# Start-up of the memory projection: the first two weight slabs and memory chunks loaded, split and multiplied in single-k steps

A Trainium2 kernel in raw Bass, reviewed for correctness before it was run.

## The reference

~~~python
import jax, jax.numpy as jnp
from jax import lax
import numpy as np
D_MODEL = 2048
BATCH = 1
SEQ = 512
DEPTH = 2
CHUNK = 64
N_MEM = 256
N_A_LAYERS = DEPTH // 2
N_B_LAYERS = DEPTH - N_A_LAYERS
D_RNN = 3 * D_MODEL // 4
RNN_BLOCK = 128
N_RNN_BLOCKS = D_RNN // RNN_BLOCK
CONV_WIDTH = 4
LRU_C = 8.0
SB_HEAD_DIM = 128
D_SB = 3 * D_MODEL // 4
N_SB_HEADS = D_SB // SB_HEAD_DIM
N_MEM_HEADS = 4
MEM_HEAD_DIM = 128
D_MEM = N_MEM_HEADS * MEM_HEAD_DIM
D_MIX = D_RNN + D_MEM
Q_BLOCK = 128
EPS = 1e-6
kernel_name = "yoco_rglru_stickbreaking_memory_trunk"
def rms_norm(x, g):
    xf = x.astype(jnp.float32)
    y = xf * lax.rsqrt(jnp.mean(xf * xf, axis=-1, keepdims=True) + EPS)
    return (y * g.astype(jnp.float32)).astype(x.dtype)
def memory_attention(q, mem_k, mem_v):
    b, t, _ = q.shape
    qh = q.reshape(b, t, N_MEM_HEADS, MEM_HEAD_DIM)
    kh = mem_k.reshape(b, N_MEM, N_MEM_HEADS, MEM_HEAD_DIM)
    vh = mem_v.reshape(b, N_MEM, N_MEM_HEADS, MEM_HEAD_DIM)
    s = jnp.einsum('bthd,bmhd->bhtm', qh, kh).astype(jnp.float32) * (MEM_HEAD_DIM ** -0.5)
    p = jax.nn.softmax(s, axis=-1).astype(vh.dtype)
    o = jnp.einsum('bhtm,bmhd->bthd', p, vh)
    return o.reshape(b, t, D_MEM)
def causal_depthwise_conv(x, w, bias):
    y = lax.conv_general_dilated(
        x, w[:, None, :], window_strides=(1,), padding=[(CONV_WIDTH - 1, 0)],
        dimension_numbers=('NWC', 'WIO', 'NWC'), feature_group_count=x.shape[-1])
    return y + bias
def rg_lru(x, w_r, b_r, w_i, b_i, lam):
    b, t, _ = x.shape
    xb = x.reshape(b, t, N_RNN_BLOCKS, RNN_BLOCK)
    r = jax.nn.sigmoid(jnp.einsum('btnc,ncd->btnd', xb, w_r).reshape(b, t, D_RNN) + b_r)
    i = jax.nn.sigmoid(jnp.einsum('btnc,ncd->btnd', xb, w_i).reshape(b, t, D_RNN) + b_i)
    log_a = (-LRU_C * jax.nn.softplus(-lam.astype(jnp.float32))) * r.astype(jnp.float32)
    a = jnp.exp(log_a)
    u = jnp.sqrt(-jnp.expm1(2.0 * log_a)) * (i * x).astype(jnp.float32)
    def combine(left, right):
        a1, h1 = left
        a2, h2 = right
        return a1 * a2, a2 * h1 + h2
    _, h = lax.associative_scan(combine, (a, u), axis=1)
    return h.astype(x.dtype)
def stick_breaking_attention(q, k, v):
    b, t, _ = q.shape
    n_blk = t // Q_BLOCK
    qh = q.reshape(b, n_blk, Q_BLOCK, N_SB_HEADS, SB_HEAD_DIM).transpose(1, 0, 3, 2, 4)
    kh = k.reshape(b, t, N_SB_HEADS, SB_HEAD_DIM).transpose(0, 2, 1, 3)
    vh = v.reshape(b, t, N_SB_HEADS, SB_HEAD_DIM).transpose(0, 2, 1, 3)
    key_pos = jnp.arange(t)
    scale = SB_HEAD_DIM ** -0.5
    def one_block(args):
        q_blk, blk = args
        q_pos = blk * Q_BLOCK + jnp.arange(Q_BLOCK)
        mask = key_pos[None, :] < q_pos[:, None]
        z = jnp.einsum('bhqd,bhkd->bhqk', q_blk, kh).astype(jnp.float32) * scale
        log_beta = jax.nn.log_sigmoid(z)
        log_keep = jnp.where(mask, jax.nn.log_sigmoid(-z), 0.0)
        later = lax.cumsum(log_keep, axis=3, reverse=True) - log_keep
        w = jnp.where(mask, jnp.exp(log_beta + later), 0.0)
        return jnp.einsum('bhqk,bhkd->bhqd', w.astype(vh.dtype), vh)
    o = lax.map(one_block, (qh, jnp.arange(n_blk)))
    return o.transpose(1, 0, 3, 2, 4).reshape(b, t, D_SB)
def layer_a(h, g_norm, w_in, conv_w, conv_b, w_r, b_r, w_i, b_i, lam, w_out, mem_k, mem_v):
    u = rms_norm(h, g_norm)
    proj = u @ w_in
    x_rnn, g_rnn, q_mem, g_mem = jnp.split(proj, [D_RNN, 2 * D_RNN, 2 * D_RNN + D_MEM], axis=-1)
    x_rnn = causal_depthwise_conv(x_rnn, conv_w, conv_b)
    y_rnn = rg_lru(x_rnn, w_r, b_r, w_i, b_i, lam) * jax.nn.silu(g_rnn)
    y_mem = memory_attention(q_mem, mem_k, mem_v) * jax.nn.silu(g_mem)
    return h + jnp.concatenate([y_rnn, y_mem], axis=-1) @ w_out
def layer_b(h, g_norm, w_in, w_out, k_sb, v_sb, mem_k, mem_v):
    u = rms_norm(h, g_norm)
    proj = u @ w_in
    q_sb, g_sb, q_mem, g_mem = jnp.split(proj, [D_SB, 2 * D_SB, 2 * D_SB + D_MEM], axis=-1)
    y_sb = stick_breaking_attention(q_sb, k_sb, v_sb) * jax.nn.silu(g_sb)
    y_mem = memory_attention(q_mem, mem_k, mem_v) * jax.nn.silu(g_mem)
    return h + jnp.concatenate([y_sb, y_mem], axis=-1) @ w_out
def setup_inputs(seed: int = 0) -> dict:
    key = jax.random.key(seed)
    ks = jax.random.split(key, 24)
    f32 = jnp.float32
    def normal(k, shape, scale):
        return jax.random.normal(k, shape, f32) * scale
    def gain(k, shape):
        return 1.0 + 0.02 * jax.random.normal(k, shape, f32)
    a_pow = jax.random.uniform(ks[13], (N_A_LAYERS, D_RNN), f32, 0.9, 0.999)
    s = a_pow ** (1.0 / LRU_C)
    lru_lambda = jnp.log(s) - jnp.log1p(-s)
    return {
        "x": normal(ks[0], (BATCH, SEQ, D_MODEL), 1.0),
        "mem": normal(ks[1], (BATCH, N_MEM, D_MODEL), 1.0),
        "mem_norm": gain(ks[2], (D_MODEL,)),
        "w_mem_kv": normal(ks[3], (DEPTH, D_MODEL, 2 * D_MEM), D_MODEL ** -0.5),
        "norm_a": gain(ks[4], (N_A_LAYERS, D_MODEL)),
        "w_in_a": normal(ks[5], (N_A_LAYERS, D_MODEL, 2 * D_RNN + 2 * D_MEM), D_MODEL ** -0.5),
        "conv_w": normal(ks[6], (N_A_LAYERS, CONV_WIDTH, D_RNN), CONV_WIDTH ** -0.5),
        "conv_b": normal(ks[7], (N_A_LAYERS, D_RNN), 0.01),
        "w_rec_gate": normal(ks[8], (N_A_LAYERS, N_RNN_BLOCKS, RNN_BLOCK, RNN_BLOCK), RNN_BLOCK ** -0.5),
        "b_rec_gate": normal(ks[9], (N_A_LAYERS, D_RNN), 0.01),
        "w_in_gate": normal(ks[10], (N_A_LAYERS, N_RNN_BLOCKS, RNN_BLOCK, RNN_BLOCK), RNN_BLOCK ** -0.5),
        "b_in_gate": normal(ks[11], (N_A_LAYERS, D_RNN), 0.01),
        "lru_lambda": lru_lambda,
        "w_out_a": normal(ks[12], (N_A_LAYERS, D_MIX, D_MODEL), D_MIX ** -0.5),
        "kv_norm": gain(ks[14], (D_MODEL,)),
        "w_kv": normal(ks[15], (D_MODEL, 2 * D_SB), D_MODEL ** -0.5),
        "norm_b": gain(ks[16], (N_B_LAYERS, D_MODEL)),
        "w_in_b": normal(ks[17], (N_B_LAYERS, D_MODEL, 2 * D_SB + 2 * D_MEM), D_MODEL ** -0.5),
        "w_out_b": normal(ks[18], (N_B_LAYERS, D_SB + D_MEM, D_MODEL), (D_SB + D_MEM) ** -0.5),
        "final_norm": gain(ks[19], (D_MODEL,)),
    }
def reference(x, mem, mem_norm, w_mem_kv, norm_a, w_in_a, conv_w, conv_b, w_rec_gate, b_rec_gate,
              w_in_gate, b_in_gate, lru_lambda, w_out_a, kv_norm, w_kv, norm_b, w_in_b, w_out_b,
              final_norm):
    mem_n = rms_norm(mem, mem_norm)
    h = x
    k_sb = None
    v_sb = None
    for layer in range(DEPTH):
        mem_k, mem_v = jnp.split(mem_n @ w_mem_kv[layer], 2, axis=-1)
        if layer < N_A_LAYERS:
            h = layer_a(h, norm_a[layer], w_in_a[layer], conv_w[layer], conv_b[layer],
                        w_rec_gate[layer], b_rec_gate[layer], w_in_gate[layer], b_in_gate[layer],
                        lru_lambda[layer], w_out_a[layer], mem_k, mem_v)
            if layer == N_A_LAYERS - 1:
                k_sb, v_sb = jnp.split(rms_norm(h, kv_norm) @ w_kv, 2, axis=-1)
        else:
            j = layer - N_A_LAYERS
            h = layer_b(h, norm_b[j], w_in_b[j], w_out_b[j], k_sb, v_sb, mem_k, mem_v)
    return rms_norm(h, final_norm)
_drawn_inputs = setup_inputs
def setup_inputs(seed=0):
    import zlib
    import numpy as np
    out = dict(_drawn_inputs(seed))
    spreads = {}
    factors = {'mem_norm': 8.0,
     'norm_a': 6.601,
     'b_rec_gate': 8.0,
     'b_in_gate': 8.0,
     'kv_norm': 8.0,
     'norm_b': 8.0,
     'final_norm': 2.916}
    for name, (base, spread) in spreads.items():
        noise = np.random.default_rng([zlib.crc32(name.encode()), seed]).standard_normal(out[name].shape)
        drawn = base * np.exp(spread * noise) if base else spread * noise
        out[name] = __import__('jax').numpy.asarray(drawn.astype(out[name].dtype))
    for name, factor in factors.items():
        out[name] = (out[name] * factor).astype(out[name].dtype)
    return out
~~~

## The kernel before

This version passed the check below.

Parts that the change does not touch are left out, as marked.

~~~python
from contextlib import ExitStack
import concourse.bass as bass
from concourse import mybir
P = 128
T = 512
D = 2048
NK = D // P
KS = 4
C = 512
NT = T // P
M = 256
NMB = M // P
DR = 3 * D // 4
NB = DR // P
NPAIR = NB // 4
MH = 4
EPS = 1e-6
LRU_C = 8.0
SCALE = float(P) ** -0.5
CONV = 4
G_MEM = 0
G_A = 4
G_OUTA = 12
G_KV = 12
G_B = 15
G_OUTB = 23
N_PROJ = 28
U_PROJ = (4 * G_OUTA, 4 * G_OUTB + N_PROJ)
HALF = T // 2
KQ = NK // 2
LAST = ({"p1": 1, "p7": 3, "p2": 6, "p4": 7, "p5": 9, "p6": 11, "p3": 13},
        {"p5": 15, "p7": 17, "p1": 19, "p6": 21, "p3": 23, "p2": 25, "p4": 27},
        {"p5": 15, "p6": 17, "p3": 19, "p1": 21, "p2": 23, "p7": 25, "p4": 27})
RAW = [(0, 1, 0, 1, 3, 4)[u] if u < 6 else (2, 3, 0, 1)[(u - 6) % 4] for u in range(N_PROJ)]
VC = DR // 2
PRODUCTS = (("p1", 0), ("p2", 2), ("p3", 1), ("p5", 0), ("p4", 3), ("p6", 2), ("p7", 3))
V_TILES = KQ * len(PRODUCTS)
SUM_SLABS = (3, 4, 6, 7, 9, 10)
F_MEM, F_X = 0, 4
H_UNITS = ((0, 0), (0, 1), (1, 0), (1, 1), (3, 0), (2, 0), (3, 1), (2, 1))
WT_WIDTH = (512, 512, 256)
Z_ORDER = ((1, 3, 0), (0, 2, 384), (2, 2, 0), (3, 1, 0))
F32 = mybir.dt.float32
F32R = mybir.dt.float32r
ALU = mybir.AluOpType
ACT = mybir.ActivationFunctionType
AX_X = mybir.AxisListType.X
# ... lines 48 to 68 left out
def trunk(nc, x, x_t, mem, mem_t, gain_cols, chan_cols, w_mem_kv, w_in_a, w_rec_gate, w_in_gate,
# ... lines 70 to 75 left out
    y_dram = nc.dram_tensor("y_scratch", [NK, P, T], F32, kind="Internal").ap()
    y2_dram = nc.dram_tensor("y2_scratch", [NK, P, T], F32, kind="Internal").ap()
    h_dram = nc.dram_tensor("h_scratch", [T, D], F32, kind="Internal").ap()
    h_v = h_dram.rearrange("(t p) n -> p t n", p=P)
    sums_dram = nc.dram_tensor("weight_sums", [4, 4, KQ * P, C], F32, kind="Internal").ap()
# ... lines 81 to 85 left out
    ht_dram = nc.dram_tensor("ht_scratch", [NK, P, T], F32, kind="Internal").ap()
    v_sums = nc.dram_tensor("value_sums", [KQ * P, 4 * VC], F32, kind="Internal").ap()
# ... lines 88 to 94 left out
    kv_dram = nc.dram_tensor("kv_scratch", [NB, P, 4, T], F32, kind="Internal").ap()
    with ExitStack() as ctx:
        def sb(name, shape, dt=F32):
            return ctx.enter_context(nc.sbuf_tensor(name, shape, dt))
        def sem(name):
            return ctx.enter_context(nc.semaphore(name))
# ... lines 101 to 114 left out
        XR = 4 * (T + 4)
# ... lines 116 to 228 left out
        main = ctx.enter_context(nc.psum_tensor("main", [P, 4, C], F32))
        aux = ctx.enter_context(nc.psum_tensor("aux", [P, 4, C], F32))
# ... lines 231 to 350 left out
        def _(sp):
            extra = [0]
            def load_slab(G, j, src, rows=None):
                sp.wait_ge(lo_ready, 4 * (4 * G + j - 1 + extra[0]))
                sp.dma_start(w_raw[:, j % 2, :, :],
                             src[C * j:C * (j + 1), :].rearrange("(k p) n -> p k n", p=P)
                             ).then_inc(w_loaded[j % 2], 16)
            def load_fill(f, src):
                sp.wait_ge(fill_lo, 4 * (f - 1))
# ... lines 360 to 362 left out
                    for j in range(4):
                        load_slab(G, j, w[:, bass.ds(col, C)])
                for j in range(4):
                    if G0 == G_B and j < 2:
                        sp.wait_ge(v_lo, (V_TILES - 2, V_TILES)[j])
                    load_slab(G0, j, w[:, 0:C])
                    if G0 == G_A and j == 0:
                        load_fill(F_X + 3, x_tv[3])
                    if G0 == G_A and j < 2:
                        sp.dma_start(x_nat[:, 2 + j, :], x_v[:, 2 + j, :]).then_inc(nat_loaded[1], 16)
                with sp.Fori(0, NPAIR - 1) as i:
                    group(2 * i + (G0 + 1), C * i + DR)
                    group(2 * i + (G0 + 2), C * i + C)
                for q in range(2 * NPAIR - 1, 2 * NPAIR + 2):
                    group(G0 + q, in_column(q))
            w_0 = w_mem_kv[0, 0:C, 0:C].rearrange("(k p) n -> p k n", p=P)
            w_1 = w_mem_kv[0, C:2 * C, 0:C].rearrange("(k p) n -> p k n", p=P)
            w_2 = w_mem_kv[0, 2 * C:3 * C, 0:C].rearrange("(k p) n -> p k n", p=P)
            def load_mem(c):
                sp.dma_start(m_raw[c], mem_t[c, :, NK:]).then_inc(m_loaded[c], 16)
            sp.dma_start(w_raw[:, 0, 0, :], w_0[:, 0, :]).then_inc(w_first[0], 16)
            sp.dma_start(m_raw[0][:, M:2 * M], mem_t[0, :, NK + M:NK + 2 * M]).then_inc(f_first[1], 16)
            sp.dma_start(w_raw[:, 0, 1, :], w_0[:, 1, :]).then_inc(w_first[1], 16)
            sp.dma_start(m_raw[0][:, 2 * M:], mem_t[0, :, NK + 2 * M:]).then_inc(m_loaded[0], 16)
            sp.dma_start(w_raw[:, 0, 2, :], w_0[:, 2, :]).then_inc(w_first[2], 16)
            sp.dma_start(w_raw[:, 0, 3, :], w_0[:, 3, :]).then_inc(w_loaded[0], 16)
            load_mem(1)
            sp.dma_start(w_raw[:, 1, 0:2, :], w_1[:, 0:2, :]).then_inc(w_second, 16)
            sp.dma_start(w_raw[:, 1, 2:4, :], w_1[:, 2:4, :]).then_inc(w_loaded[1], 16)
            load_mem(2)
            sp.dma_start(four(1), w_2).then_inc(w_third, 16)
            load_mem(3)
            for m in range(4):
                for j in range(4):
                    if 4 * m + j >= 3:
                        load_slab(m, j, w_mem_kv[m // 2, :, C * (m % 2):C * (m % 2) + C])
                    if m == 0 and j == 3:
                        sp.dma_start(chan[:], chan_cols).then_inc(chan_loaded, 16)
                    if 4 * m + j in (3, 4):
                        t = 4 * m + j - 3
                        sp.dma_start(mem_nat[:, t, :], mem_v[:, t, :]).then_inc(m_loaded[t], 16)
                    if m in (1, 2) and j == 2:
                        load_fill(F_X + m - 1, x_tv[m - 1])
                    if m == 3 and j == 0:
                        load_fill(F_X + 2, x_tv[2])
                    if m == 3 and j in (1, 3):
                        sp.dma_start(x_nat[:, j // 2, :], x_v[:, j // 2, :]).then_inc(nat_loaded[0], 16)
            load_in(wa, G_A)
            def load_proj(s, u):
                b11, _, b21, b22, t1, t2, t3, t4 = weights(s, u // 14)
# ... lines 413 to 420 left out
                elif u < 4:
                    sp.wait_ge(lo_ready, 4 * (U_PROJ[s] + u - 1))
                elif u >= 7:
                    sp.wait_ge(lo_ready, 4 * (U_PROJ[s] + u - (2 if u == 7 else 3)))
                sp.dma_start(proj_raw[RAW[u]], w[C * c:C * (c + 1), :].rearrange("(k p) n -> p k n", p=P)
                             ).then_inc(proj_loaded[RAW[u]], 16)
# ... lines 427 to 460 left out
            def load_value(n):
                if n in (1, 2):
                    sp.wait_ge(lo_ready, 4 * (4 * (G_KV + 2) + 3 + extra[0]))
                elif n in (3, 4, 5):
                    sp.wait_ge(lo_ready, 4 * (4 * (G_KV + 2) + 4 + extra[0]))
                elif n:
                    sp.wait_ge(v_lo, n - 4)
# ... lines 468 to 487 left out
        def _(pool):
# ... lines 489 to 500 left out
            def move(n, dst, src, op):
                for r in range(4):
                    rows = slice(2 * P * r, 2 * P * r + 2 * P)
                    pool.dma_start(dst[rows], src[rows], accum_op=op).then_inc(sums_made[n], 16)
            def store_ht(c):
                pool.wait_ge(h_raw, (2, 4, 8, 7)[c])
# ... lines 507 to 520 left out
            def store_value(m):
                pool.wait_ge(vo_lo, 2 * m + 2)
                for r in range(2):
                    for t in range(2):
                        at = P * (2 * (m // 2) + t)
                        pool.dma_start(kv_dram[6 * (m % 2):6 * (m % 2) + 6, :, 2 + r, at:at + P].rearrange("h p d -> p h d"),
                                       v_out[m][r][:, t, :].rearrange("p (h d) -> p h d", h=6).bitcast(F32)
                                       ).then_inc(v_stored[m], 16)
            pool.wait_ge(sumsq_ready, NMB + NT)
            for n in range(4):
                b11, b12, b21, b22, t1, t2, t3, t4 = weights(n // 2, n % 2)
# ... lines 532 to 544 left out
                move(n, t1, b11, ALU.bypass)
                move(n, t3, b12, ALU.bypass)
                pool.wait_ge(sums_made[n], 16 * 8)
                move(n, t1, b12, ALU.add)
                move(n, t3, b22, ALU.add)
                pool.wait_ge(sums_made[n], 16 * 16)
                move(n, t2, t1, ALU.bypass)
                pool.wait_ge(sums_made[n], 16 * 20)
                move(n, t2, b22, ALU.add)
                pool.wait_ge(sums_made[n], 16 * 24)
                move(n, t4, t2, ALU.bypass)
                pool.wait_ge(sums_made[n], 16 * 28)
                move(n, t4, b21, ALU.add)
        @blk.scalar
        def _(act):
            extra = [0]
            def split(G, j, gain=None):
                raw = w_raw[:, j % 2]
                if isinstance(G, int) and 4 * G + j == 1:
                    act.wait_ge(w_second, 16)
                else:
                    act.wait_ge(slab_done, 4 * G + j - 1 + extra[0])
                    if isinstance(G, int) and 4 * G + j == 2:
                        raw = four(1)
                        act.wait_ge(w_third, 16)
                    else:
                        act.wait_ge(w_loaded[j % 2], 16 * (2 * G + j // 2 + j % 2))
                if gain is None:
                    for k in (0, 2):
                        nc.scalar.activation(w_hi[:, j % 2, k:k + 2, :], raw[:, k:k + 2, :], ACT.Copy
                                             ).then_inc(hi_ready, 2)
                    return
                for k in range(KS):
                    s = gain[:, KS * j + k:KS * j + k + 1]
                    if isinstance(G, int) and 4 * G + j == 1 and k == 2:
                        act.wait_ge(w_loaded[1], 16)
                    nc.scalar.activation(w_hi[:, j % 2, k, :], raw[:, k, :], ACT.Copy, scale=s
                                         ).then_inc(hi_ready, 1)
            def split_next(G, j, gain=None, next_gain=None):
                if j < 3:
                    split(G, j + 1, gain)
                else:
                    split(G + 1, 0, next_gain)
            def h_fill(q):
                ks, banks = h_unit(q)
                act.wait_ge(h_tr, q + 1)
                if q == 0:
                    act.wait_ge(a_lo, 16)
                if q == 2:
                    act.wait_ge(h_squares, 4)
                if q == 4:
                    act.wait_ge(a_lo, 20)
                c, second = H_UNITS[q]
                raw = h_raw_at[c][:, 2 * second:2 * second + 2, :]
                nc.scalar.activation(raw, banks, ACT.Copy).then_inc(h_raw, 1)
                act.wait_ge(h_raw, q + 1)
                act.wait_ge(slab_done, U_PROJ[0] + (20 if q < 4 else N_PROJ))
                for k in range(2):
                    kk = ks.start + k
                    nc.scalar.activation(act_hi[:, kk, :], raw[:, k, :], ACT.Copy, scale=g_kv[:, kk:kk + 1]
                                         ).then_inc(h_hi, 1)
            def fill_mem(c):
                act.wait_ge(m_loaded[c], 16)
                nc.scalar.activation(memt_hi[:, 4 * c:4 * c + 4, :], m_tiles[c], ACT.Copy).then_inc(fill_hi, 4)
            def fill_x(c, freed=None):
                f = F_X + c
                act.wait_ge(f_loaded[f % 2], 16 * (f // 2 - 1))
                if freed is not None:
                    act.wait_ge(slab_done, freed)
                nc.scalar.activation(act_hi[:, 4 * c:4 * c + 4, :], f_raw[:, f % 2], ACT.Copy).then_inc(fill_hi, 4)
            def squares_of(rows, t):
                for c in range(4):
                    last = nc.scalar.activation(four(0)[:, c, :], rows[:, t, C * c:C * c + C], ACT.Square,
                                                accum_out=ss[:, t, c:c + 1])
                last.then_inc(sumsq_ready, 1)
            def proj_split(s, u):
                act.wait_ge(slab_done, U_PROJ[s] + u - 1)
                act.wait_ge(proj_loaded[RAW[u]], 16 * raw_loads(s, u))
                for k in (0, 2):
                    nc.scalar.activation(w_hi[:, u % 2, k:k + 2, :], proj_raw[RAW[u]][:, k:k + 2, :], ACT.Copy
                                         ).then_inc(hi_ready, 2)
            def y_split(src, slot, h):
                ks, tok = place(slot, h)
                nc.scalar.activation(act_hi[:, ks, tok], src, ACT.Copy).then_inc(a_hi, 1)
            def y_quad(src, slot):
                for h in range(2):
                    y_split(src[:, 4 * h:4 * h + 4, :], slot, h)
            def root(n, k=4):
                act.wait_ge(ms_ready, n)
                nc.scalar.activation(rms[:, 0:k], ms[:, 0:k], ACT.Sqrt).then_inc(rms_ready, 1)
            def keys_out(L):
                act.wait_ge(kmt_done, L + 1)
                for n in range(2):
                    last = nc.scalar.activation(km[:, L, 2 * n:2 * n + 2, :],
                                                aux[:, n, :].rearrange("p (a m) -> p a m", a=2), ACT.Copy)
                last.then_inc(kmt_read, 1)
            act.dma_start(m_first[0], mem_t[0, :, 0:NK + M]).then_inc(f_first[0], 16)
            act.dma_start(gains[:], gain_cols).then_inc(gains_loaded, 16)
            act.wait_ge(const_step, 1)
            nc.scalar.activation(nmx[:], ones[:, 0:4], ACT.Square)
            act.wait_ge(f_first[0], 16)
            for k in range(KS):
                if k:
                    act.wait_ge(f_first[1] if k == 1 else m_loaded[0], 16)
                    nc.scalar.activation(memt_hi[:, k, :], m_tiles[0][:, k, :], ACT.Copy
                                         ).then_inc(fill_hi, 2 if k == 1 else 1)
                act.wait_ge(w_first[k] if k < 3 else w_loaded[0], 16)
                nc.scalar.activation(w_hi[:, 0, k, :], w_raw[:, 0, k, :], ACT.Copy, scale=g_first[:, k:k + 1]
                                     ).then_inc(hi_ready, 1)
            act.wait_ge(gains_loaded, 16)
            for m in range(4):
                for j in range(4):
                    if m == 0:
                        if j:
                            fill_mem(j)
                            split(0, j, g_mem)
                        if j == 3:
                            split(1, 0, g_mem)
                        continue
                    split_next(m, j, g_mem, g_mem if m < 3 else g_a)
                    if m == 1 and j == 0:
                        act.wait_ge(lam_in, 1)
                        nc.scalar.activation(lt[:, 1, :], lt[:, 0, :], ACT.Exp).then_inc(lam_exp, 1)
                    if m == 1 and j in (0, 1):
                        act.wait_ge(m_loaded[j], 32)
                        if j:
                            act.wait_ge(sumsq_ready, 1)
                        squares_of(mem_nat, j)
                    if m == 1 and j == 2:
                        root(1, NMB)
                    if (m, j) in ((2, 1), (3, 3)):
                        keys_out(m - 2)
                    if j == 3:
                        fill_x(m - 1, 14 if m == 3 else None)
            def x_squares(t):
                act.wait_ge(nat_loaded[t // 2], 32)
                act.wait_ge(sumsq_ready, NMB + t)
                squares_of(x_nat, t)
            def mem_scores(L, n):
# ... lines 684 to 688 left out
            def mem_probs_out(L, n):
                act.wait_ge(pt_done, 4 * L + n + 1)
                for m in range(NMB):
                    nc.scalar.activation(pmt_hi[:, m, :], aux[:, 2 + m, :], ACT.Copy).then_inc(pt_hi, 1)
            def mem_head(L, n):
                nc.scalar.activation(mk_hi[:, n % 2, :], km[:, L, n, :], ACT.Copy)
                nc.scalar.activation(mv_hi[:, n % 2, :, :], vm[:, L, :, P * n:P * n + P], ACT.Copy).then_inc(mkv_hi, 1)
            def queries(G, b):
                act.wait_ge(bank_free, 4 * G + b - 7)
                nc.scalar.activation(q_hi[:, b, :], xr[:, b, 3:3 + T], ACT.Copy).then_inc(q_hi_ready, 1)
            def gate_sigmoid(G):
                act.wait_ge(bank_free, 4 * G - 4)
# ... lines 701 to 704 left out
            def mem_branch(L, G, gain, n_y, y):
                for j in range(4):
# ... lines 707 to 724 left out
                    if j == 2:
                        act.wait_ge(k1_loaded[0], 32 * L + 16)
                        act.wait_ge(slab_done, 4 * G + 2 + extra[0])
                        y_quad(q_k1[0], 0)
                    if j == 3:
# ... lines 730 to 740 left out
            def project(s, late, load_r, u_r):
                def copy_p1(n, banks):
                    act.wait_ge(slab_done, U_PROJ[s] + LAST[n]["p1"] + 1)
                    nc.scalar.activation(s1, banks, ACT.Copy).then_inc(p1_copied, 1)
                def copy_p6():
                    act.wait_ge(slab_done, U_PROJ[s] + LAST[2]["p6"] + 1)
                    act.wait_ge(psum_read, 14 * s + 7)
                    nc.scalar.activation(s1, main[:, 2:4, :], ACT.Copy).then_inc(p1_copied, 1)
                for u in range(3, N_PROJ):
                    proj_split(s, u)
                    if u == 3:
                        copy_p1(0, main[:, 0:2, :])
                    if u == u_r[0]:
                        act.wait_ge(lo_ready, 4 * (U_PROJ[s] + 6))
                    if u in u_r:
                        load_r(u_r.index(u))
# ... lines 757 to 796 left out
            with act.Fori(0, NPAIR) as i:
                for q in range(2):
                    G = 2 * i + (G_A + 1 + q)
                    for j in range(4):
# ... lines 801 to 811 left out
                        if slot in (0, 1):
                            for b in (2 * slot, 2 * slot + 1):
                                act.wait_ge(xc_ready, 4 * i + b + 1)
                                nc.scalar.activation(xc_hi[:, b, :], xc[:, b, :], ACT.Copy).then_inc(xc_high, 1)
                        if slot in (1, 2):
                            for b in (2 * slot - 2, 2 * slot - 1):
# ... lines 818 to 822 left out
                        if slot == 3:
# ... lines 824 to 827 left out
                            for b in range(4):
                                nc.scalar.activation(ra[:, b, :], ra[:, b, :], ACT.Exp,
                                                     scale=c_neg[:, bass.ds(4 * i + b, 1)]).then_inc(decay_ready, 1)
                        if slot == 5:
                            act.wait_ge(v_ready, i + 1)
# ... lines 833 to 1016 left out
            with act.Fori(0, NPAIR) as i:
                for q in range(2):
                    G = 2 * i + (G_B + 1 + q)
# ... lines 1020 to 1073 left out
            def row_scale(t):
                act.wait_ge(scale_ready, max(t, 1))
                o = h2[:, t, 0:2, :]
                nc.scalar.activation(o, o, ACT.Copy, scale=rstd[:, t:t + 1]).then_inc(scaled[0], 1)
            def late_b(u):
                if u in (16, 18, 20, 22):
# ... lines 1080 to 1093 left out
            for t in range(2):
                quadrant_squares(3, 1, 0, (t,))
                act.wait_ge(sq_ready, 15 + t)
                nc.scalar.activation(rms[:, 2 + t:3 + t], ss[:, 2 + t, 3:4], ACT.Sqrt, bias=mx[:, 2 + t:3 + t],
                                     scale=1.0 / D).then_inc(rms_ready, 1)
                row_scale(2 + t)
            act.wait_ge(scaled[0], 4)
            act.dma_start(out_v[:, 3, 0:2 * C], h2[:, 3, 0:2].rearrange("p c n -> p (c n)")).then_inc(out_stored, 16)
        @blk.vector
        def _(dve):
            ch = Chain(dve, dve_chain)
            V = nc.vector
            extra = [0]
            def split(G, j, gain=None, hooks=()):
                if gain is None:
                    for k in (0, 2):
                        if k in hooks:
                            hooks[k]()
                        dve.wait_ge(hi_ready, 4 * (4 * G + j + extra[0]) + k + 2)
                        V.tensor_tensor(w_lo[:, j % 2, k:k + 2, :], w_raw[:, j % 2, k:k + 2, :],
                                        w_hi[:, j % 2, k:k + 2, :].bitcast(F32), ALU.subtract).then_inc(lo_ready, 2)
                    return
                raw = four(1) if isinstance(G, int) and 4 * G + j == 2 else w_raw[:, j % 2]
                for k in range(KS):
                    if k in hooks:
                        hooks[k]()
                    dve.wait_ge(hi_ready, 4 * (4 * G + j + extra[0]) + k + 1)
                    lo, hi = w_lo[:, j % 2, k, :], w_hi[:, j % 2, k, :].bitcast(F32)
                    V.scalar_tensor_tensor(lo, raw[:, k, :], gain[:, KS * j + k:KS * j + k + 1], hi,
                                           ALU.mult, ALU.subtract).then_inc(lo_ready, 1)
            def split_next(G, j, gain=None, next_gain=None, hooks=()):
                if j < 3:
# ... lines 1126 to 1136 left out
            def fill_mem(c):
                dve.wait_ge(fill_hi, 4 * (F_MEM + c) + 4)
                V.tensor_tensor(memt_lo[:, 4 * c:4 * c + 4, :], m_tiles[c], memt_hi[:, 4 * c:4 * c + 4, :].bitcast(F32),
                                ALU.subtract).then_inc(fill_lo, 4)
            def fill_x(c):
                dve.wait_ge(fill_hi, 4 * (F_X + c) + 4)
                V.tensor_tensor(act_lo[:, 4 * c:4 * c + 4, :], f_raw[:, c % 2],
                                act_hi[:, 4 * c:4 * c + 4, :].bitcast(F32), ALU.subtract).then_inc(fill_lo, 4)
# ... lines 1145 to 1147 left out
            def proj_split(s, u, hooks=()):
                for k in (0, 2):
                    if k in hooks:
                        hooks[k]()
                    dve.wait_ge(hi_ready, 4 * (U_PROJ[s] + u) + k + 2)
                    V.tensor_tensor(w_lo[:, u % 2, k:k + 2, :], proj_raw[RAW[u]][:, k:k + 2, :],
                                    w_hi[:, u % 2, k:k + 2, :].bitcast(F32), ALU.subtract).then_inc(lo_ready, 2)
            def y_split(s, n, src, slot, h):
                ks, tok = place(slot, h)
# ... lines 1157 to 1169 left out
            def bank(G, b):
                if b == 3:
                    dve.wait_ge(slab_done, 4 * G + 4 + extra[0])
                else:
                    dve.wait_ge(bank_done, 3 * G + b - 7)
# ... lines 1175 to 1190 left out
                for n in (13, 11, 9, 7, 5, 3, 1):
                    ch.link(V.tensor_tensor(lt[:, 3, :], lt[:, 3, :], lt[:, 2, :], ALU.mult))
                    ch.link(V.tensor_scalar(lt[:, 3, :], lt[:, 3, :], 1.0 / n, None, ALU.add))
                ch.link(V.tensor_tensor(lt[:, 3, :], lt[:, 3, :], lt[:, 1, :], ALU.mult))
                ch.link(V.tensor_scalar(lt[:, 1, :], lam, -1.0, 0.0, ALU.mult, ALU.max))
                ch.link(V.scalar_tensor_tensor(lt[:, 2, :], lt[:, 3, :], 2.0, lt[:, 1, :], ALU.mult, ALU.add))
                V.tensor_scalar(c_neg[:], lt[:, 2, :], -LRU_C, None, ALU.mult).then_inc(lam_ready, 1)
                V.tensor_scalar(c_pos[:], lt[:, 2, :], LRU_C, None, ALU.mult).then_inc(lam_ready, 1)
            def mem_out(m):
                for b in range(NMB):
                    if b == 0:
                        dve.wait_ge(bank_done, m + 1)
                    else:
                        dve.wait_ge(slab_done, 4 * m + 4)
                    dst = stage[:, b, :] if m % 2 == 0 else vm[:, m // 2, b, :]
                    ins = V.tensor_scalar(dst, main[:, 2 * (m % 2) + b, :], rstd_m[:, b:b + 1], None, ALU.mult)
                    ins.then_inc(bank_free, 1)
            dve.wait_ge(f_first[0], 16)
            ch.link(V.tensor_copy(memt_hi[:, 0, :], m_first[1]))
            for k in range(KS):
                if k:
                    dve.wait_ge(fill_hi, k + 1)
                V.tensor_tensor(memt_lo[:, k, :], m_tiles[0][:, k, :] if k else m_first[1],
                                memt_hi[:, k, :].bitcast(F32), ALU.subtract).then_inc(fill_lo, 1)
                dve.wait_ge(hi_ready, k + 1)
                V.scalar_tensor_tensor(w_lo[:, 0, k, :], w_raw[:, 0, k, :], g_first[:, k:k + 1],
                                       w_hi[:, 0, k, :].bitcast(F32), ALU.mult, ALU.subtract).then_inc(lo_ready, 1)
            dve.wait_ge(gains_loaded, 16)
            dve.wait_ge(const_step, 5)
            V.tensor_copy(ones_r[:], ones[:])
            for m in range(4):
                for j in range(4):
                    if m == 0:
                        if j:
                            fill_mem(j)
                            split(0, j, g_mem)
                        if j == 3:
                            split(1, 0, g_mem)
                            dve.wait_ge(chan_loaded, 16)
                            ch.link(V.tensor_scalar(lt[:, 0, :], lam, -1.0, None, ALU.mult))
                            V.tensor_tensor(lt[:, 0, :], lam, lt[:, 0, :], ALU.min).then_inc(lam_in, 1)
                        continue
                    split_next(m, j, g_mem, g_mem if m < 3 else g_a)
                    if m == 1 and j == 1:
                        mean_of(NMB, NMB)
                    if m == 1 and j == 2:
                        inverse_root(1, rstd_m, NMB)
                        mem_out(0)
                    if j == 3:
                        fill_x(m - 1)
                        mem_out(m)
            def rstd_rows(n):
# ... lines 1243 to 1253 left out
            def branch_out(G, b):
                bank(G, b)
                V.tensor_tensor(xr[:, b, 3:3 + T], main[:, b, :], rstd_bc[:], ALU.mult).then_inc(bank_free, 1)
            def gate_out(G, b):
                bank(G, b)
                V.tensor_tensor(gg[:, b, :], main[:, b, :], rstd_bc[:], ALU.mult).then_inc(bank_free, 1)
            def mem_max(L, n):
                dve.wait_ge(ms_done, 4 * L + n + 1)
# ... lines 1262 to 1329 left out
            def project(s, r, r_loaded):
# ... lines 1331 to 1333 left out
                def product(n, name):
                    dve.wait_ge(slab_done, U_PROJ[s] + LAST[n][name] + 1)
                r11, r12, r21, r22 = views(0)
                for u in range(3, 14):
# ... lines 1338 to 1390 left out
            def second_sums():
                dve.wait_ge(slab_done, U_PROJ[0] + LAST[1]["p6"] + 1)
                V.tensor_tensor(s1, aux[:, 2:4, :], s1, ALU.add).then_inc(psum_read, 1)
                dve.wait_ge(psum_read, 10)
                V.tensor_tensor(s3, main[:, 2:4, :], s1, ALU.add).then_inc(psum_read, 1)
                dve.wait_ge(psum_read, 11)
            def fifth(s, r22, r12):
# ... lines 1398 to 1415 left out
            for i in range(NPAIR):
                for q in range(2):
                    G = 2 * i + (G_A + 1 + q)
# ... lines 1419 to 1652 left out
            PER_B = 4 * 4 * 3 + 1 + 1
            with dve.Fori(0, NPAIR) as i:
                ch.enter(i, PER_B)
                for q in range(2):
                    G = 2 * i + (G_B + 1 + q)
# ... lines 1658 to 1717 left out
            def last_product(name):
                dve.wait_ge(slab_done, U_PROJ[1] + LAST[2][name] + 1)
            def pair_gains(n):
                dve.wait_ge(sq_ready, 2 * n + 2)
# ... lines 1722 to 1729 left out
            for u in range(16, N_PROJ):
# ... lines 1731 to 1734 left out
                if u == 27:
                    last_product("p7")
                    for t in range(2):
                        V.tensor_tensor(r22[:, t, :], r22[:, t, :], main[:, t, :], ALU.subtract).then_inc(quadrant, 1)
                proj_split(1, u)
                if u == 17:
# ... lines 1741 to 1786 left out
            def last_row(t):
# ... lines 1788 to 1791 left out
                o, row = r21[:, t, :], 2 + t
                V.tensor_tensor(o, main[:, 2 + t, :], o, ALU.add).then_inc(quadrant, 1)
                if t:
                    dve.wait_ge(quadrant, 8)
# ... lines 1796 to 1815 left out
        def _(pe):
            TE = nc.tensor
            def three_passes(o, a, b, first=True, final=True):
                TE.matmul(o, a[0], b[0], start=first, stop=False)
                TE.matmul(o, a[0], b[1], start=False, stop=False)
                return TE.matmul(o, a[1], b[0], start=False, stop=final)
            extra = [0]
            def slab(G, j, form, hooks=()):
# ... lines 1824 to 1826 left out
                for t in range(nt):
# ... lines 1828 to 1837 left out
                    for k in range(KS):
                        kk = KS * j + k
                        if t == 0:
                            pe.wait_ge(lo_ready, 4 * (4 * G + j + extra[0]) + k + 1)
                        w = (w_hi[:, p, k, :], w_lo[:, p, k, :])
                        if form == "M":
# ... lines 1844 to 1849 left out
                    if j == 3 and t < nt - 1:
                        last.then_inc(bank_done, 1)
                last.then_inc(slab_done, 1)
            def h_transposed(q):
                _, banks = h_unit(q)
                if q < 4:
                    pe.wait_ge(psum_read, 9)
                    pe.wait_ge(r_done, 2)
                    if q:
                        pe.wait_ge(h_raw, q)
                else:
                    pe.wait_ge(r_done, 3)
                    pe.wait_ge(psum_read, 12 if H_UNITS[q][0] == 3 else 14)
                    if q > 5:
                        pe.wait_ge(h_raw, q - 1)
                for k in range(2):
                    for t in range(NT):
                        last = TE.transpose(banks[:, k, P * t:P * t + P], h_rows(q, t, k), ident[:])
                last.then_inc(h_tr, 1)
            def await_fill(f):
                pe.wait_ge(fill_lo, 4 * f + 4)
            def warm_up(n):
                for _ in range(n):
                    TE.matmul(main[:, 3, 0:P], ones[:], ones[:], start=True, stop=True)
            def first_slab():
                for k in range(KS):
                    pe.wait_ge(fill_lo, k + 1)
                    pe.wait_ge(lo_ready, k + 1)
                    for t in range(NMB):
                        rows = slice(P * t, P * t + P)
                        last = three_passes(main[:, t, :], (memt_hi[:, k, rows], memt_lo[:, k, rows]),
                                            (w_hi[:, 0, k, :], w_lo[:, 0, k, :]), k == 0, False)
                last.then_inc(slab_done, 1)
            pe.wait_ge(const_step, 1)
            warm_up(11)
            first_slab()
            pe.wait_ge(const_ready, 3)
            def keys_transposed(L):
                pe.wait_ge(bank_free, 4 * L + 2)
                if L:
                    pe.wait_ge(kmt_read, L)
                for h in range(MH):
                    for b in range(NMB):
                        last = TE.transpose(aux[:, h // 2, M * (h % 2) + P * b:M * (h % 2) + P * b + P],
                                            stage[:, b, P * h:P * h + P], ident[:])
                last.then_inc(kmt_done, 1)
            for m in range(4):
                for j in range(4):
                    if m == 0 and j == 0:
                        continue
                    if m == 0:
                        await_fill(F_MEM + j)
                    slab(m, j, "M", {0: lambda m=m: keys_transposed(m - 2)} if (m, j) in ((2, 1), (3, 3)) else {})
            def rstd_row(n):
                pe.wait_ge(diag_ready, n)
                TE.matmul(aux[:, 3, :], ones_r[:], diag_hi[:].rearrange("p t n -> p (t n)"), start=True, stop=False)
                TE.matmul(aux[:, 3, :], ones_r[:], diag_lo[:].rearrange("p t n -> p (t n)"), start=False, stop=True
                          ).then_inc(bc_done, 1)
            def gates(i, b):
                pe.wait_ge(xc_low, 4 * i + b + 1)
                if b == 0:
                    pe.wait_ge(gw_lo, i + 1)
                if b >= 2:
                    pe.wait_ge(gates_read, 4 * i + b - 1)
                for n in range(2):
                    last = three_passes(aux[:, 2 * (b % 2) + n, :], (gate_hi[:, n, b, :], gate_lo[:, n, b, :]),
                                        (xc_hi[:, b, :], xc_lo[:, b, :]))
# ... lines 1917 to 1951 left out
            def steps(s, u, banks, slot, c, t, ks):
                k_all, tok = place(slot)
                rows = slice(tok.start + P * t, tok.start + P * t + P)
                for k in ks:
                    kk = k_all.start + KS * c + k
                    if t == 0 and k % 2 == 0:
                        pe.wait_ge(lo_ready, 4 * (U_PROJ[s] + u) + k + 2)
                    last = three_passes(banks[:, t, :], (act_hi[:, kk, rows], act_lo[:, kk, rows]),
                                        (w_hi[:, u % 2, k, :], w_lo[:, u % 2, k, :]),
                                        KS * c + k == 0, KS * c + k == KQ - 1)
                return last
            def half(s, u, banks, slot, c, before=None):
                for t in range(2):
                    if before:
                        before(t)
                    last = steps(s, u, banks, slot, c, t, range(KS))
                last.then_inc(slab_done, 1)
                return last
            def project(s, G_next):
                m01, m23, a01, a23 = main[:, 0:2, :], main[:, 2:4, :], aux[:, 0:2, :], aux[:, 2:4, :]
                A, R = 20 * s, 14 * s
# ... lines 1973 to 2153 left out
def kernel(**inputs):
# ... lines 2155 to 2172 left out
    for name, v in data.items():
        a = np.ascontiguousarray(v)
        arrays[f"in_{name}"] = a
        args[name] = nc.dram_tensor(f"in_{name}", a.shape, mybir.dt.from_np(a.dtype), kind="ExternalInput").ap()
    args["out"] = nc.dram_tensor("out", (1, T, D), F32, kind="ExternalOutput").ap()
# ... lines 2178 to 2181 left out
~~~

## The change

The change extends the fine-grained start from one slab to two, so that TensorE begins earlier and waits less while the first weights arrive. The loads of slab 1 and memory chunk 1 are cut into smaller transfers that reuse existing semaphores with a second threshold. ScalarE and VectorE run one eight-step loop over both slabs. TensorE issues the high-by-high pass as soon as the high parts exist, then the two correction passes as the low parts follow.

~~~diff
--- before.py
+++ after.py
@@ -377,22 +377,27 @@
                     group(G0 + q, in_column(q))
             w_0 = w_mem_kv[0, 0:C, 0:C].rearrange("(k p) n -> p k n", p=P)
             w_1 = w_mem_kv[0, C:2 * C, 0:C].rearrange("(k p) n -> p k n", p=P)
             w_2 = w_mem_kv[0, 2 * C:3 * C, 0:C].rearrange("(k p) n -> p k n", p=P)
-            def load_mem(c):
-                sp.dma_start(m_raw[c], mem_t[c, :, NK:]).then_inc(m_loaded[c], 16)
+            def load_mem(c, k=0, n=KS):
+                return sp.dma_start(m_raw[c][:, M * k:M * (k + n)], mem_t[c, :, NK + M * k:NK + M * (k + n)])
             sp.dma_start(w_raw[:, 0, 0, :], w_0[:, 0, :]).then_inc(w_first[0], 16)
-            sp.dma_start(m_raw[0][:, M:2 * M], mem_t[0, :, NK + M:NK + 2 * M]).then_inc(f_first[1], 16)
+            load_mem(0, 1, 1).then_inc(f_first[1], 16)
             sp.dma_start(w_raw[:, 0, 1, :], w_0[:, 1, :]).then_inc(w_first[1], 16)
-            sp.dma_start(m_raw[0][:, 2 * M:], mem_t[0, :, NK + 2 * M:]).then_inc(m_loaded[0], 16)
+            load_mem(0, 2, 2).then_inc(m_loaded[0], 16)
             sp.dma_start(w_raw[:, 0, 2, :], w_0[:, 2, :]).then_inc(w_first[2], 16)
             sp.dma_start(w_raw[:, 0, 3, :], w_0[:, 3, :]).then_inc(w_loaded[0], 16)
-            load_mem(1)
-            sp.dma_start(w_raw[:, 1, 0:2, :], w_1[:, 0:2, :]).then_inc(w_second, 16)
-            sp.dma_start(w_raw[:, 1, 2:4, :], w_1[:, 2:4, :]).then_inc(w_loaded[1], 16)
-            load_mem(2)
+            load_mem(1, 0, 2).then_inc(f_first[1], 16)
+            sp.wait_ge(w_first[1], 16)
+            sp.dma_start(w_raw[:, 1, 0, :], w_1[:, 0, :]).then_inc(w_first[1], 16)
+            sp.dma_start(w_raw[:, 1, 1, :], w_1[:, 1, :]).then_inc(w_second, 16)
+            sp.wait_ge(w_first[2], 16)
+            load_mem(1, 2, 2).then_inc(m_loaded[1], 16)
+            sp.dma_start(w_raw[:, 1, 2, :], w_1[:, 2, :]).then_inc(w_first[2], 16)
+            sp.dma_start(w_raw[:, 1, 3, :], w_1[:, 3, :]).then_inc(w_loaded[1], 16)
+            load_mem(2).then_inc(m_loaded[2], 16)
             sp.dma_start(four(1), w_2).then_inc(w_third, 16)
-            load_mem(3)
+            load_mem(3).then_inc(m_loaded[3], 16)
             for m in range(4):
                 for j in range(4):
                     if 4 * m + j >= 3:
                         load_slab(m, j, w_mem_kv[m // 2, :, C * (m % 2):C * (m % 2) + C])
@@ -559,26 +564,21 @@
         def _(act):
             extra = [0]
             def split(G, j, gain=None):
                 raw = w_raw[:, j % 2]
-                if isinstance(G, int) and 4 * G + j == 1:
-                    act.wait_ge(w_second, 16)
+                act.wait_ge(slab_done, 4 * G + j - 1 + extra[0])
+                if isinstance(G, int) and 4 * G + j == 2:
+                    raw = four(1)
+                    act.wait_ge(w_third, 16)
                 else:
-                    act.wait_ge(slab_done, 4 * G + j - 1 + extra[0])
-                    if isinstance(G, int) and 4 * G + j == 2:
-                        raw = four(1)
-                        act.wait_ge(w_third, 16)
-                    else:
-                        act.wait_ge(w_loaded[j % 2], 16 * (2 * G + j // 2 + j % 2))
+                    act.wait_ge(w_loaded[j % 2], 16 * (2 * G + j // 2 + j % 2))
                 if gain is None:
                     for k in (0, 2):
                         nc.scalar.activation(w_hi[:, j % 2, k:k + 2, :], raw[:, k:k + 2, :], ACT.Copy
                                              ).then_inc(hi_ready, 2)
                     return
                 for k in range(KS):
                     s = gain[:, KS * j + k:KS * j + k + 1]
-                    if isinstance(G, int) and 4 * G + j == 1 and k == 2:
-                        act.wait_ge(w_loaded[1], 16)
                     nc.scalar.activation(w_hi[:, j % 2, k, :], raw[:, k, :], ACT.Copy, scale=s
                                          ).then_inc(hi_ready, 1)
             def split_next(G, j, gain=None, next_gain=None):
                 if j < 3:
@@ -642,21 +642,27 @@
             act.dma_start(gains[:], gain_cols).then_inc(gains_loaded, 16)
             act.wait_ge(const_step, 1)
             nc.scalar.activation(nmx[:], ones[:, 0:4], ACT.Square)
             act.wait_ge(f_first[0], 16)
-            for k in range(KS):
+            w_tile = [(w_first[0], 16), (w_first[1], 16), (w_first[2], 16), (w_loaded[0], 16),
+                      (w_first[1], 32), (w_second, 16), (w_first[2], 32), (w_loaded[1], 16)]
+            m_tile = {1: (f_first[1], 16), 2: (m_loaded[0], 16), 4: (f_first[1], 32), 6: (m_loaded[1], 16)}
+            for k in range(2 * KS):
+                j, kk = k // KS, k % KS
+                if k == 1:
+                    act.wait_ge(fill_hi, 1)
+                if k in m_tile:
+                    act.wait_ge(*m_tile[k])
                 if k:
-                    act.wait_ge(f_first[1] if k == 1 else m_loaded[0], 16)
-                    nc.scalar.activation(memt_hi[:, k, :], m_tiles[0][:, k, :], ACT.Copy
-                                         ).then_inc(fill_hi, 2 if k == 1 else 1)
-                act.wait_ge(w_first[k] if k < 3 else w_loaded[0], 16)
-                nc.scalar.activation(w_hi[:, 0, k, :], w_raw[:, 0, k, :], ACT.Copy, scale=g_first[:, k:k + 1]
+                    nc.scalar.activation(memt_hi[:, k, :], m_tiles[j][:, kk, :], ACT.Copy).then_inc(fill_hi, 1)
+                act.wait_ge(*w_tile[k])
+                nc.scalar.activation(w_hi[:, j, kk, :], w_raw[:, j, kk, :], ACT.Copy, scale=g_first[:, k:k + 1]
                                      ).then_inc(hi_ready, 1)
             act.wait_ge(gains_loaded, 16)
             for m in range(4):
                 for j in range(4):
                     if m == 0:
-                        if j:
+                        if j >= 2:
                             fill_mem(j)
                             split(0, j, g_mem)
                         if j == 3:
                             split(1, 0, g_mem)
@@ -1205,24 +1211,24 @@
                     dst = stage[:, b, :] if m % 2 == 0 else vm[:, m // 2, b, :]
                     ins = V.tensor_scalar(dst, main[:, 2 * (m % 2) + b, :], rstd_m[:, b:b + 1], None, ALU.mult)
                     ins.then_inc(bank_free, 1)
             dve.wait_ge(f_first[0], 16)
-            ch.link(V.tensor_copy(memt_hi[:, 0, :], m_first[1]))
-            for k in range(KS):
-                if k:
-                    dve.wait_ge(fill_hi, k + 1)
-                V.tensor_tensor(memt_lo[:, k, :], m_tiles[0][:, k, :] if k else m_first[1],
+            V.tensor_copy(memt_hi[:, 0, :], m_first[1]).then_inc(fill_hi, 1)
+            for k in range(2 * KS):
+                j, kk = k // KS, k % KS
+                dve.wait_ge(fill_hi, k + 1)
+                V.tensor_tensor(memt_lo[:, k, :], m_tiles[j][:, kk, :] if k else m_first[1],
                                 memt_hi[:, k, :].bitcast(F32), ALU.subtract).then_inc(fill_lo, 1)
                 dve.wait_ge(hi_ready, k + 1)
-                V.scalar_tensor_tensor(w_lo[:, 0, k, :], w_raw[:, 0, k, :], g_first[:, k:k + 1],
-                                       w_hi[:, 0, k, :].bitcast(F32), ALU.mult, ALU.subtract).then_inc(lo_ready, 1)
+                V.scalar_tensor_tensor(w_lo[:, j, kk, :], w_raw[:, j, kk, :], g_first[:, k:k + 1],
+                                       w_hi[:, j, kk, :].bitcast(F32), ALU.mult, ALU.subtract).then_inc(lo_ready, 1)
             dve.wait_ge(gains_loaded, 16)
             dve.wait_ge(const_step, 5)
             V.tensor_copy(ones_r[:], ones[:])
             for m in range(4):
                 for j in range(4):
                     if m == 0:
-                        if j:
+                        if j >= 2:
                             fill_mem(j)
                             split(0, j, g_mem)
                         if j == 3:
                             split(1, 0, g_mem)
@@ -1870,20 +1876,28 @@
                 pe.wait_ge(fill_lo, 4 * f + 4)
             def warm_up(n):
                 for _ in range(n):
                     TE.matmul(main[:, 3, 0:P], ones[:], ones[:], start=True, stop=True)
-            def first_slab():
-                for k in range(KS):
+            def first_slabs():
+                for k in range(2 * KS):
+                    j, kk = k // KS, k % KS
+                    o = [main[:, t, :] for t in range(NMB)]
+                    a = [[x[:, k, P * t:P * t + P] for t in range(NMB)] for x in (memt_hi, memt_lo)]
+                    pe.wait_ge(fill_hi, k + 1)
+                    pe.wait_ge(hi_ready, k + 1)
+                    for t in range(NMB):
+                        TE.matmul(o[t], a[0][t], w_hi[:, j, kk, :], start=k == 0, stop=False)
                     pe.wait_ge(fill_lo, k + 1)
+                    for t in range(NMB):
+                        TE.matmul(o[t], a[1][t], w_hi[:, j, kk, :], start=False, stop=False)
                     pe.wait_ge(lo_ready, k + 1)
                     for t in range(NMB):
-                        rows = slice(P * t, P * t + P)
-                        last = three_passes(main[:, t, :], (memt_hi[:, k, rows], memt_lo[:, k, rows]),
-                                            (w_hi[:, 0, k, :], w_lo[:, 0, k, :]), k == 0, False)
-                last.then_inc(slab_done, 1)
+                        last = TE.matmul(o[t], a[0][t], w_lo[:, j, kk, :], start=False, stop=False)
+                    if kk == KS - 1:
+                        last.then_inc(slab_done, 1)
             pe.wait_ge(const_step, 1)
-            warm_up(11)
-            first_slab()
+            warm_up(10)
+            first_slabs()
             pe.wait_ge(const_ready, 3)
             def keys_transposed(L):
                 pe.wait_ge(bank_free, 4 * L + 2)
                 if L:
@@ -1894,9 +1908,9 @@
                                             stage[:, b, P * h:P * h + P], ident[:])
                 last.then_inc(kmt_done, 1)
             for m in range(4):
                 for j in range(4):
-                    if m == 0 and j == 0:
+                    if m == 0 and j < 2:
                         continue
                     if m == 0:
                         await_fill(F_MEM + j)
                     slab(m, j, "M", {0: lambda m=m: keys_transposed(m - 2)} if (m, j) in ((2, 1), (3, 3)) else {})
~~~

## The check

The check is the build for the chip, then a run in the instruction-level simulator with its race detector on. The run must end, and the outputs must be finite and agree with the reference within bounds. The ways it can end:

A. it passes
B. a data race: two accesses to the same memory (SBUF, PSUM or DRAM) that nothing orders, a PSUM bank conflict among them
C. a semaphore race: a wait that different increments can meet, or an increment or clear that is not ordered with a wait and can change what the wait sees
D. deadlock or hang: instructions wait on each other for ever, whether the build finds the cycle, the simulator stops, or the run times out
E. NaN or inf turns up in an output or on the way
F. wrong values: finite, but they differ from the reference by more than the check allows
G. a read of memory that was never written or still holds another tile's data, or an access out of bounds
H. the build refuses the kernel: no space, an operand or instruction that the hardware rules do not allow, or a check of the builder such as low-precision accumulation
I. the chip stops the program with an error

## The review, before the run

**Load semaphores, highest risk.** Three semaphores now carry two loads each, with thresholds 16 and 32.

- `w_first[1]`: SP executes `sp.wait_ge(w_first[1], 16)` before it issues the `w_1[:, 0, :]` load. Only the first transfer can satisfy 16. Safe.
- `w_first[2]`: `sp.wait_ge(w_first[2], 16)` stands before the `w_1[:, 2, :]` load. Safe.
- `f_first[1]`: `load_mem(0, 1, 1).then_inc(f_first[1], 16)` is SP's second transfer and `load_mem(1, 0, 2).then_inc(f_first[1], 16)` its seventh. SP executes no wait between them; `sp.wait_ge(w_first[1], 16)` comes after the seventh and names another semaphore.

ScalarE waits for 16 on `f_first[1]` at k = 1 and for 32 at k = 4. Both transfers can be in flight together, and a shared issuing queue does not order their completions. The Trainium skill's DMA page says a transfer's sixteen increments come from engines that finish independently, and that two in-flight transfers sharing a semaphore can satisfy the earlier threshold too soon.

Eight increments from each, or all sixteen from the later one, satisfy the k = 1 wait. `memt_hi[:, 1, :]` would then be made from a `m_tiles[0][:, 1, :]` that has not fully landed. The wait for 32 is safe, since 32 is the total. The old code put one transfer on this semaphore. This place deserves the least trust.

**Other load counts.**
- `w_loaded[1]` reaches 16 from `w_1[:, 3, :]` and 32 from `load_slab(0, 3)`, which waits for `lo_ready` 8. That implies ScalarE passed its wait for 16. `w_loaded[0]` follows the same pattern, guarded by `lo_ready` 12.
- `m_loaded[0]` and `m_loaded[1]` get their second increments from the `mem_nat` loads, after `lo_ready` 8 and 12. Safe.

**`fill_hi` with two writers.** VectorE makes the first increment with `tensor_copy(...).then_inc(fill_hi, 1)`. ScalarE executes `act.wait_ge(fill_hi, 1)` before its own first increment, so value 1 has one source. The total is 1 + 7 = 8, which `fill_mem(2)` expects before it reaches 12. The same-engine read of `memt_hi[:, 0, :]` is covered by `dve.wait_ge(fill_hi, k + 1)`, replacing `ch.link`.

**`hi_ready`, `lo_ready`, `fill_lo`.** Each rises by one per k to 8. The loops skip j < 2, so nothing is counted twice. `await_fill(2)` asks for 12, matching 8 + 4.

**Buffer reuse.** Slots 0 and 1 of `w_hi` and `w_lo` are fresh for slabs 0 and 1. `split(0, 2)` waits for `slab_done` 1, and `split(0, 3)` for 2. `first_slabs` increments `slab_done` on the last pass at k = 3 and k = 7. Removing the special case for slab 1 is sound because `split(0, 1)` is no longer called.

**PSUM.** Both slabs accumulate in `main[:, 0, :]` and `main[:, 1, :]`, separate banks. `start=k == 0` applies only to the first pass in each bank. Slab 2 continues the group. `warm_up` writes `main[:, 3]`, so ten instead of eleven has no effect on values.

**TensorE operands.** `fill_hi` and `hi_ready` cover the first pass, `fill_lo` the second and `lo_ready` the third. Splitting the three passes changes only the rounding order.

**Shapes and lifetime.** For chunks 1 to 3 the `load_mem` slices cover columns 0 to 4M, and all of them preserve the `NK` offset. `g_first` is now indexed to column 7. Its definition is not shown, but the first transfer carries `NK` = 16 leading columns. The earlier unconditional loads could not already overlap it, and `load_slab(0, 3)` waits for both slabs' splits.

**Deadlock.** SP's two new waits depend only on transfers it has already issued. The k loops of the three engines form no cycle.

The remaining doubt is whether the detector treats completions from one queue as ordered. The explicit `w_first` waits, and the old separate `w_second`, suggest it does not.

Chances: A 0.23, B 0.06, C 0.64, D 0.01, E 0.01, F 0.01, G 0.02, H 0.02, I 0.00.

Forecast: C

## The result

The version failed with a semaphore race.

~~~text
SemaphoreRace: Activation (I-934) waits for semaphore $110 f_first1 >= 16, which can be met by SP (I-81) (incremented it to 16) and also by SP (I-86) (incremented it to 32): on hardware the wait may pass after either.
~~~

## The repair

A later version passed the same check. Against the failing version:

~~~diff
--- before.py
+++ after.py
@@ -380,18 +380,19 @@
             w_2 = w_mem_kv[0, 2 * C:3 * C, 0:C].rearrange("(k p) n -> p k n", p=P)
             def load_mem(c, k=0, n=KS):
                 return sp.dma_start(m_raw[c][:, M * k:M * (k + n)], mem_t[c, :, NK + M * k:NK + M * (k + n)])
             sp.dma_start(w_raw[:, 0, 0, :], w_0[:, 0, :]).then_inc(w_first[0], 16)
             load_mem(0, 1, 1).then_inc(f_first[1], 16)
             sp.dma_start(w_raw[:, 0, 1, :], w_0[:, 1, :]).then_inc(w_first[1], 16)
             load_mem(0, 2, 2).then_inc(m_loaded[0], 16)
             sp.dma_start(w_raw[:, 0, 2, :], w_0[:, 2, :]).then_inc(w_first[2], 16)
             sp.dma_start(w_raw[:, 0, 3, :], w_0[:, 3, :]).then_inc(w_loaded[0], 16)
+            sp.wait_ge(f_first[1], 16)
             load_mem(1, 0, 2).then_inc(f_first[1], 16)
             sp.wait_ge(w_first[1], 16)
             sp.dma_start(w_raw[:, 1, 0, :], w_1[:, 0, :]).then_inc(w_first[1], 16)
             sp.dma_start(w_raw[:, 1, 1, :], w_1[:, 1, :]).then_inc(w_second, 16)
             sp.wait_ge(w_first[2], 16)
             load_mem(1, 2, 2).then_inc(m_loaded[1], 16)
             sp.dma_start(w_raw[:, 1, 2, :], w_1[:, 2, :]).then_inc(w_first[2], 16)
             sp.dma_start(w_raw[:, 1, 3, :], w_1[:, 3, :]).then_inc(w_loaded[1], 16)
             load_mem(2).then_inc(m_loaded[2], 16)
~~~

## Why

**The fault.** Two transfers raise one semaphore, and nothing holds the second back until the first has landed. SP issues `load_mem(0, 1, 1).then_inc(f_first[1], 16)` as its second transfer and `load_mem(1, 0, 2).then_inc(f_first[1], 16)` as its seventh. Between them stand four more transfers, on `w_first[1]`, `m_loaded[0]`, `w_first[2]` and `w_loaded[0]`, and no wait. The first SP wait, `sp.wait_ge(w_first[1], 16)`, comes after the seventh transfer.

ScalarE consumes both transfers through the table entries `1: (f_first[1], 16)` and `4: (f_first[1], 32)`. At k = 1, `act.wait_ge(*m_tile[k])` becomes a wait for 16. It must mean that chunk 0's tile 1 has arrived, because the next instruction reads `m_tiles[j][:, kk, :]` with j = 0 and kk = 1.

**How the message arises.** The wait for 16 is the only 16 on `f_first[1]` in the printed ScalarE code, so it is I-934. The numbers fit the SP order: I-81 is the second transfer and I-86 the seventh, five instructions later. In the simulated run, I-81 brought the value to 16 and I-86 brought it to 32. With both in flight, increments from either can supply a value of 16. The detector therefore names both as able to meet the wait.

The wait for 32 is not named. It equals the total of the two transfers, so it needs both complete. In the version before the change, only one transfer used this semaphore at this point. The first half of chunk 1 was part of `load_mem(1)`, which counted on `m_loaded[1]`.

**The repair.** One line is added: `sp.wait_ge(f_first[1], 16)` immediately before `load_mem(1, 0, 2).then_inc(f_first[1], 16)`. SP does not issue the seventh transfer until the second has delivered all sixteen increments. By the time any increment of the seventh can exist, the threshold of 16 has been reached by the second alone. ScalarE may look late and read more than 16, but tile 1 has landed in every such case.

This is a cure and not a silencing, because the seventh transfer now starts after the second has landed. It also adds no cycle: the new wait is for a transfer that SP has already issued.

The repair touches nothing else. The shared `w_first[1]` and `w_first[2]` already had the same kind of wait before their second transfers. Those lines are identical in the failing and the passing version, so they were not the fault. The new eight-step loops, the three passes of `first_slabs`, the `fill_hi` increment from VectorE and the shorter `warm_up` are also unchanged and passed.

**What stays open.** The run does not say which values would have come out of a badly ordered arrival. The cost of the added wait is not shown. A separate semaphore for the first half of chunk 1, if the kernel has one free, should also remove the race without this added wait (not run).

## On a chip

Harm is possible on a chip: the Trainium skill's DMA page says that engines finish independently and that two in-flight transfers sharing a semaphore were seen on trn2 to let a wait pass on stale data. Here a few engines finishing both transfers could fill the count to 16 while a slow engine still owes its part of tile 1, and ScalarE would build `memt_hi[:, 1, :]` from old bytes. The four transfers between the two should make the window narrower than for back-to-back transfers, but they do not close it, and no chip run is shown.

## The review in hindsight

The forecast was right, and so was the place. The deciding step was to number SP's transfers and look for a wait between the two that share a semaphore: "SP executes no wait between them; `sp.wait_ge(w_first[1], 16)` comes after the seventh and names another semaphore." Comparing this with the guarded `w_first[1]` and `w_first[2]` isolated the one unguarded case of the three.

Its closing doubt, "whether the detector treats completions from one queue as ordered", is settled by the run for this wait: it does not treat the increments of these two transfers on `f_first[1]` as ordered.

One detail was too broad. "Eight increments from each, or all sixteen from the later one" allows a case that the DMA page of the Trainium skill argues against. Both transfers span 128 partitions and so use all sixteen engines. On each engine the increment lands only after that engine's earlier writes. All sixteen from the later one would therefore mean that the earlier data had landed. The real hazard is some engines having finished both transfers while another has not finished the first. The verdict does not change.

## What to carry to other kernels

When a change gives an existing DMA semaphore a second load with a higher threshold, list every transfer that raises it in issue order. For each wait below the total, find the wait on the issuing engine that keeps the next transfer from starting until that threshold is met. A shared issuing queue is not such an order, and neither is a wait placed after the later transfer. If several semaphores are reused in the same way, check each one separately: here two had the guard and the third did not.
